# A change to a kernel

A Trainium2 kernel in raw Bass. Each change is traced through the code before it is run; then its result is given, and at the end why.

## The inputs

From the reference program:

~~~python
D_MODEL = 2048
BATCH = 1
SEQ = 256
DEPTH = 1
N_BRANCH = 4
BRANCH_WIDTH = D_MODEL // 4
LRU_WIDTH = BRANCH_WIDTH
LRU_BLOCKS = 8
LRU_BLOCK_DIM = LRU_WIDTH // LRU_BLOCKS
LRU_CONV = 4
LRU_C = 8.0
POOL_WIDTH = BRANCH_WIDTH
POOL_WINDOWS = (2, 4, 8, 16)
POOL_GROUPS = 4
POOL_GROUP_DIM = POOL_WIDTH // POOL_GROUPS
SCONV_WIDTH = BRANCH_WIDTH
SCONV_K = 3
ATTN_HEADS = 8
HEAD_DIM = BRANCH_WIDTH // ATTN_HEADS
ATTN_WIDTH = ATTN_HEADS * HEAD_DIM
Q_BLOCK = 128
D_FF = 4 * D_MODEL
EPS = 1e-6
IN_SIZES = (LRU_WIDTH, POOL_WIDTH, 3 * SCONV_WIDTH, 3 * ATTN_WIDTH, ATTN_HEADS, N_BRANCH * D_MODEL)
N_IN = sum(IN_SIZES)
HEAD_DIM_2 = 128
DIL_GROUPS = ((128, 1), (512, 4), (2048, 16))
HEADS_PER_DIL_GROUP = 4
N_HEADS_A = HEADS_PER_DIL_GROUP * len(DIL_GROUPS)
N_HEADS_B = 4
WIDTH_A = N_HEADS_A * HEAD_DIM_2
WIDTH_B = N_HEADS_B * HEAD_DIM_2
A_OUT = HEADS_PER_DIL_GROUP * HEAD_DIM_2
D_IN = 3 * WIDTH_A + 3 * WIDTH_B + 2 * D_MODEL
D_FF_2 = 5632
CONV_WIDTH = 3
def setup_inputs(seed=0):
    out = dict(first_inputs(seed))
    for name, value in second_inputs(seed + 1).items():
        if name != "x":
            out[name + "_2"] = value
    return out
def setup_inputs(seed=0):
    import zlib
    import numpy as np
    out = dict(_drawn_inputs(seed))
    spreads = {}
    factors = {'lru_br': 40.266, 'lru_bi': 28.859, 'q_norm_g': 4.137, 'k_norm_g': 4.253, 'conv_b_2': 8.0}
    for name, (base, spread) in spreads.items():
        noise = np.random.default_rng([zlib.crc32(name.encode()), seed]).standard_normal(out[name].shape)
        drawn = base * np.exp(spread * noise) if base else spread * noise
        out[name] = __import__('jax').numpy.asarray(drawn.astype(out[name].dtype))
    for name, factor in factors.items():
        out[name] = (out[name] * factor).astype(out[name].dtype)
    return out
~~~

## The kernel

This version passes the check below. Parts that the changes do not touch are left out, as marked.

~~~python
from contextlib import ExitStack
import numpy as np
import concourse.bass as bass
from concourse import mybir
F32 = mybir.dt.float32
F32R = mybir.dt.float32r
ACT = mybir.ActivationFunctionType
ALU = mybir.AluOpType
AX = mybir.AxisListType
P = 128
S = 256
D = 2048
KT = D // P
BW = 512
BT = BW // P
DFF = 8192
DFF2 = 5632
N_F = 4096
N_G = 4104
HEADS = 8
HD = 64
N_G2 = 6144
SLOTS = 4
GROUPS = 3
EPS = 1e-6
NEG = -1.0e30
RING = 4
LEAD = 3
TINY = 2.0 ** -116
HD2_SCALE = 128.0 ** -0.5
def param_columns():
    sizes = [("g_mix", 16), ("g_mlp", 16), ("g_mix_pre2", 16), ("g_mix_post2", 16), ("g_ffn_pre2", 16),
             ("g_ffn_post2", 16), ("lru_conv_w", 16), ("lru_conv_b", 4), ("lru_br", 4), ("lru_bi", 4),
             ("lru_lambda", 4), ("pool_scale", 4), ("sconv_w", 12), ("q_g", 1), ("k_g", 1), ("forget_b", 1),
             ("conv_w2", 3 * 88), ("conv_b2", 88)]
    at, cols = 0, {}
    for name, n in sizes:
        cols[name] = at
        at += n
    return cols, at
def slope(head):
    return float(np.float32(2.0) ** np.float32(-8.0 * (head + 1) / (SLOTS * GROUPS)))
def constants():
    p = np.arange(P)[:, None]
    f = np.arange(P)[None, :]
    ident = (p == f)
    ones = np.ones((P, P))
    common = np.concatenate([ident, ones], 1).astype(np.float32)
    same_head = (p // HD == f // HD)
    causal = np.where(f <= p, 0.0, NEG)
# ... lines 51 to 59 stand in the diff
        ok = (dist >= 0) & (dist % dil == 0) & (dist <= span)
        groups.append(np.where(ok, -dist, NEG))
    strict = p < f
    before01 = np.concatenate([strict, np.ones((P, P))], 1)
# ... lines 64 to 70 stand in the diff
        self.quarter, self.group, self.half = quarter, group, half
        self.piece0 = self.unit0 = self.bodies = self.copied0 = 0
        self.count0 = {}
ADDS = {
    "scaled": {"gate": [1, 1, 1, 1], "up": [1, 1], "upconv": [1, 1], "final": [1, 1]},
    "acted": {"up": [1, 1], "upconv": [1, 1], "final": [1, 1]},
    "conv_base": {"upconv": [1, 1]},
    "conv_tap": {"upconv": [2, 2]},
    "conv_done": {"upconv": [0, 1]},
    "merged": {"branch4s": [0, 0, 0, 1], "branch2s": [0, 1, 0, 1], "resid": [1, 1], "accsq": [1, 1, 1, 1]},
    "high_out": {"branch4s": [0, 0, 0, 1], "branch2s": [0, 1, 0, 1], "up": [1, 1], "resid": [1, 1],
                 "upconv": [0, 1]},
    "squared": {"resid": [1, 1], "mix": [1, 1], "accsq": [1, 1, 1, 1]},
    "sq_added": {"resid": [1, 1], "mix": [1, 1], "accsq": [1, 1, 1, 1]},
}
def folded(ph, j):
    return ph.kind.startswith("branch") or ph.kind == "ple" or last_direct(ph, j)
def last_direct(ph, j):
    return ph.name in ("w_out2_end", "ffn_down2_end") and j == ph.U - 1
def plan():
    ph = [Phase("proj", 2, 2, 4, name="proj_0"), Phase("proj", 8, 2, 4, name="proj_a"),
          Phase("proj", 6, 2, 4, name="proj_b")]
    for step, q in (("gates", 0), ("gates", 1), ("mix", 0), ("mix", 1),
                    ("gates", 2), ("mix", 2), ("gates", 3), ("mix", 3)):
        if step == "gates":
            ph.append(Phase("gate", 8, 2, 4, name=f"gates_a{q}", quarter=q))
        else:
            ph.append(Phase("branch4s" if q == 3 else "branch4", 8, 4, 1, name=f"mix_a{q}", quarter=q))
    ph.append(Phase("resid", 8, 2, 4, name="w_out"))
    for g in range(4):
        ph.append(Phase("up", 8, 2, 4, name=f"mlp_up{g}", group=g))
        ph.append(Phase("resid" if g == 3 else "accum", 8, 2, 4, name=f"mlp_down{g}", group=g))
    for h in range(2):
        ph.append(Phase("proj", 8, 2, 4, name=f"slots{h}", half=h))
        ph.append(Phase("proj", 1, 1, 4, name=f"slots{h}_end", half=h))
    ph.append(Phase("proj", 6, 2, 4, name="stick"))
    for h in range(2):
        ph.append(Phase("gate", 8, 4, 4, name=f"gates_b{h}", half=h))
        ph.append(Phase("branch2s" if h else "branch2", 8, 4, 1, name=f"mix_b{h}", half=h))
    ph.append(Phase("mix", 6, 2, 4, name="w_out2"))
    ph.append(Phase("mix", 2, 2, 4, name="w_out2_end"))
    ph.append(Phase("ple", 2, 2, 0, name="ple0", half=0))
    for g, n in enumerate((8, 8, 6)):
        ph.append(Phase("upconv", 2 * n, 2, 4, name=f"ffn_up{g}", group=g))
        if g == 2:
            ph.append(Phase("accsq", 4, 4, 3, name="ffn_down2", group=g))
            ph.append(Phase("accsq", 4, 4, 3, name="ffn_down2_end", group=g))
# ... lines 118 to 146 left out
        return buf[:, at:at + n, :]
    return buf[:, bass.ds(at, n), :]
def tile(buf, at):
    return tiles(buf, at).rearrange("p o n -> p (o n)")
def flat3(buf, t):
    return buf[:, t:t + 3, :].rearrange("p o n -> p (o n)").rearrange("p (e n) -> p e n", e=2)
def zview(buf, t):
    return buf[:, t:t + 2, :].rearrange("p o n -> p (o n)")[:, 0:3 * P]
def build(nc, A, out):
    PH = plan()
    BY = {x.name: x for x in PH}
    COL, NPAR = param_columns()
    with ExitStack() as ctx:
        def sb(name, shape, dt=F32):
            return ctx.enter_context(nc.sbuf_tensor(name, shape, dt))
        def sem(name):
            return ctx.enter_context(nc.semaphore(name))
        raw = sb("raw", [P, RING, 4 * S])
        wh = sb("w_high", [P, RING, 4 * S], F32R)
        wl = sb("w_low", [P, RING, 4 * S], F32R)
        act_a = sb("act_a", [P, KT, 2 * S], F32R)
        act_b = sb("act_b", [P, KT, 2 * S], F32R)
        G = sb("gates", [P, 32, S])
        PJ = sb("proj", [P, 34, S])
        par = sb("params", [P, NPAR])
        common = sb("common", [P, 2 * P])
        cbuf = sb("small_ops", [P, 2192])
        bcopy = sb("bcopy", [P, 2, 2, S])
        summ = sb("summ", [P, 2, 2, S])
        sqt = sb("sqt", [P, 2, 2, S])
        sqacc = sb("sqacc", [P, 2, S])
        rstd = sb("rstd", [P, S])
        rms_buf = sb("rms", [P, S])
        stat = sb("stat", [P, 84])
        wf_s = sb("w_f_split", [P, 2, KT, HEADS], F32R)
        ps = ctx.enter_context(nc.psum_tensor("ps_gemm", [P, 2, 2, 2 * S], F32))
        pm = ctx.enter_context(nc.psum_tensor("ps_small", [P, 4, 2 * S], F32))
        ident, ones = common[:, 0:P], common[:, P:2 * P]
        wr_bd = cbuf[:, 0:512].rearrange("p (c n) -> p c n", c=4)
        wi_bd = cbuf[:, 512:1024].rearrange("p (c n) -> p c n", c=4)
        pool_w = cbuf[:, 1024:1536].rearrange("p (c n) -> p c n", c=4)
        w_f = cbuf[:, 1536:1664].rearrange("p (k n) -> p k n", k=KT)
        same_head = cbuf[:, 1664:1792]
        mask3 = cbuf[:, 1792:2176]
        inv16 = cbuf[:, 2176:2192]
        dist = cbuf[:, 0:768].rearrange("p (g n) -> p g n", g=GROUPS)
# ... lines 193 to 199 stand in the diff
        def pcol(name, i=0):
            c = COL[name]
            if isinstance(i, int):
                return par[:, c + i:c + i + 1]
            return par[:, bass.ds(i + c, 1)]
        MERGE_A = ["mix_a0", "mix_a1", "gates_a2", "mix_a2", "gates_a3"]
        MERGE_B = ["mix_b0", "gates_b1"]
        raw_full = [sem(f"raw_full{s}") for s in range(RING)]
        high_ready = sem("high_ready")
        split_done = sem("split_done")
        w_used = sem("w_used")
        b_copied = sem("b_copied")
        summed = sem("summed")
        epi_done = sem("epi_done")
        step = {k: sem(k) for k in ADDS}
# ... lines 215 to 222 stand in the diff
        sq0_ready, sq0_added, hi0, lo0 = sem("sq0_ready"), sem("sq0_added"), sem("hi0"), sem("lo0")
        acc_reset, ssq_ready, rms_ready, rstd_ready = (
            sem("acc_reset"), sem("ssq_ready"), sem("rms_ready"), sem("rstd_ready"))
        act_chain, dve_chain, pool_chain = sem("act_chain"), sem("dve_chain"), sem("pool_chain")
        chain = {"act": 0, "dve": 0, "pool": 0}
        act_gate, pool_gate = sem("act_gate"), sem("pool_gate")
        zeroed, bd_zeroed = sem("zeroed"), sem("bd_zeroed")
        y_high, y_done = sem("y_high"), sem("y_done")
        wf_high, wf_low = sem("wf_high"), sem("wf_low")
        f_logits, f_biased, f_log, cum_ready, cumt_ps, cumt_ready = (
            sem(n) for n in ("f_logits", "f_biased", "f_log", "cum_ready", "cumt_ps", "cumt_ready"))
        nscale_ready, sp_exp = sem("nscale_ready"), sem("sp_exp")
        lru_base, lru_u, lru_ps, lru_act, lru_pre, lru_sqrt, lru_h = (
            sem(n) for n in ("lru_base", "lru_u", "lru_ps", "lru_act", "lru_pre", "lru_sqrt", "lru_h"))
        win_ready, pooled, pool_ps, pool_y = (sem(n) for n in ("win_ready", "pooled", "pool_ps", "pool_y"))
        sc_z, sc_base, sc_y = sem("sc_z"), sem("sc_base"), sem("sc_y")
        at_sq, at_ssq, at_rms, at_qk, at_vps, at_v = (
            sem(n) for n in ("at_sq", "at_ssq", "at_rms", "at_qk", "at_vps", "at_v"))
        at_lg, at_max, at_exp, at_ri, at_p, at_pt, at_ptc, at_o = (
            sem(n) for n in ("at_lg", "at_max", "at_exp", "at_ri", "at_p", "at_pt", "at_ptc", "at_o"))
        b_q, b_vps, b_v, b_lg, b_max, b_exp, b_ri, b_p, b_pt, b_ptc, b_o = (
            sem("b_" + n) for n in ("q", "vps", "v", "lg", "max", "exp", "ri", "p", "pt", "ptc", "o"))
        s_q, s_vps, s_v = sem("s_q"), sem("s_vps"), sem("s_v")
        s_z, s_abs, s_ln, s_lnb, s_suf, s_logw, s_w, s_o = (
            sem("s_" + n) for n in ("z", "abs", "ln", "lnb", "suf", "logw", "w", "o"))
        m_high, m_low = sem("m_high"), sem("m_low")
        p_high, p_low, in_ple, ple_ps = sem("p_high"), sem("p_low"), sem("in_ple"), sem("ple_ps")
        pn_gain, pn_t, pn_r_dve, pn_r_pool, pn_high, pn_low, pn_sq, pn_added = (
            sem("pn_" + n) for n in ("gain", "t", "r_dve", "r_pool", "high", "low", "sq", "added"))
        def rows(w):
            return w.rearrange("(t p) n -> p t n", p=P)
        W = {k: rows(A[k]) for k in ("w_in", "w_branch", "w_out", "w_mlp_up", "w_mlp_down", "w_in_2",
                                     "w_branch_a_2", "w_branch_b_2", "w_out_2", "w_up_2", "w_down_2",
                                     "w_ple_in_2", "w_ple_gate_2")}
        x_v = rows(A["x_t"])
        p_v = rows(A["p_t"])
        out_v = rows(out)
        def source(ph, i, j, s):
            u = i * ph.U + j
            n, q = ph.name, ph.quarter
            k0 = 4 * s
            if n == "proj_0":
                w, c = "w_in", u * 256
            elif n == "proj_a":
                w, c = "w_in", u * 256 + 512
            elif n == "proj_b":
                w, c = "w_in", u * 256 + 2560
# ... lines 270 to 273 left out
            elif n.startswith("gates_b"):
                w, c = "w_in_2", i * D + (N_G2 + ph.half * 1024 + j * 256)
            elif n.startswith("gates_a"):
                w, c = "w_in", i * D + (N_G + q * 512 + j * 256)
            elif n.startswith("mix_b"):
                w, c = ("w_branch_a_2", "w_branch_b_2")[j % 2], i * 512 + (ph.half * 1024 + j // 2 * 256)
            elif n.startswith("mix_a"):
                w, c, k0 = "w_branch", i * 256 + q * 512, 4 * j
# ... lines 282 to 285 left out
            elif n.startswith("ffn_up"):
                w, c = "w_up_2", i * 256 + (j * DFF2 + ph.group * D)
            elif n.startswith("mlp_up"):
                w, c = "w_mlp_up", u * 256 + ph.group * D
# ... lines 290 to 328 left out
        def threaded(eng, pending, ph, piece, stages, started=0, once=None):
# ... lines 330 to 334 left out
            first = max(ahead - 1 if ph.ppu > 1 else ahead, started)
            for u in range(started, first):
# ... lines 337 to 339 left out
            for u in range(first, ahead):
# ... lines 341 to 438 left out
        def _(sp):
            sp.sem_inc(split_done, RING)
            ng = COL["g_mlp"]
            sp.dma_start(par[:, 0:ng], A["params"][:, 0:ng]).then_inc(in_gain, 16)
# ... lines 443 to 454 left out
            for s in range(1, 4):
                x_chunk(s + 1, 4 * s, 4)
                if s == 3:
                    sp.dma_start(common[:], A["common"]).then_inc(in_common, 16)
                    sp.dma_start(par[:, ng:NPAR], A["params"][:, ng:NPAR]).then_inc(in_par, 16)
# ... lines 460 to 478 left out
        def _(pe):
# ... lines 480 to 482 left out
            def piece(ph, x_in, need, i, j, s, need_tile=None):
# ... lines 484 to 489 left out
                for k in range(4):
# ... lines 491 to 493 left out
                    first = s == 0 and k == 0
                    final = s == ph.ppu - 1 and k == 3
                    for t in range(2):
                        o = k * S + t * P
                        if folded(ph, j):
                            nc.tensor.matmul(ps[:, g, t, 0:S], wh[:, at, o:o + P], high(x),
                                             start=first, stop=False, skip_group_check=True)
                            nc.tensor.matmul(ps[:, g, t, 0:S], wh[:, at, o:o + P], x[:, S:2 * S],
                                             start=False, stop=False, skip_group_check=True)
                        else:
                            nc.tensor.matmul(ps[:, g, t, :], wh[:, at, o:o + P], x,
                                             start=first, stop=False, skip_group_check=True)
# ... lines 506 to 576 left out
            pe.wait_ge(in_common, 16)
# ... lines 578 to 580 left out
            for k in range(KT):
                nc.tensor.matmul(pm[0:HEADS, 0, 0:S], wf_s[:, 0, k, :], act_a[:, k, 0:S], start=(k == 0), stop=False)
                nc.tensor.matmul(pm[0:HEADS, 0, 0:S], wf_s[:, 0, k, :], act_a[:, k, S:2 * S], start=False,
                                 stop=False)
                last = nc.tensor.matmul(pm[0:HEADS, 0, 0:S], wf_s[:, 1, k, :], act_a[:, k, 0:S], start=False,
                                        stop=(k == KT - 1))
            last.then_inc(f_logits, 1)
            fill = straight([(BY["proj_b"], from_buf(act_a), None), (BY["gates_a0"], from_buf(act_a), None),
                             (BY["gates_a1"], from_buf(act_a), None)])
            pe.wait_ge(in_c1, 21 * 16)
            for c in range(BT):
                take(fill, 3)
                pe.wait_ge(lru_u, 3 * (c + 1))
                if c:
                    pe.wait_ge(lru_act, c)
                nc.tensor.matmul(pm[:, 1, 0:S], wr_bd[:, c, :], tile(G, 16), start=True, stop=True)
                nc.tensor.matmul(pm[:, 1, S:2 * S], wi_bd[:, c, :], tile(G, 16), start=True,
                                 stop=True).then_inc(lru_ps, 1)
                pe.wait_ge(pooled, c + 1)
                if c:
                    pe.wait_ge(pool_y, c)
                nc.tensor.matmul(pm[:, 2, 0:S], pool_w[:, c, :], tile(G, 25), start=True,
                                 stop=True).then_inc(pool_ps, 1)
                if c == 0:
                    pe.wait_ge(cum_ready, 1)
                    for q in range(2):
                        last = nc.tensor.transpose(pm[:, 0, 256 + 8 * q:264 + 8 * q],
                                                   PJ[0:HEADS, 32, q * P:q * P + P], ident[0:HEADS, 0:HEADS])
                    last.then_inc(cumt_ps, 1)
                take(fill, 3)
            pe.wait_ge(cumt_ready, 1)
            for c in range(BT):
                take(fill, 2)
                pe.wait_ge(at_sq, c + 1)
                if c:
                    pe.wait_ge(y_high, 12 + c)
                nc.tensor.matmul(pm[:, 0, :], same_head, G[:, 16:18, :].rearrange("p o n -> p (o n)"),
                                 start=True, stop=True).then_inc(at_ssq, 1)
                if c:
                    pe.wait_ge(at_max, c)
                else:
                    pe.wait_ge(lru_act, BT)
                for q in range(2):
                    last = nc.tensor.transpose(pm[:, 1, q * P:q * P + P], PJ[:, 28 + c, q * P:q * P + P], ident)
                last.then_inc(at_vps, 1)
                take(fill, 6)
                pe.wait_ge(at_qk, c + 1)
                pe.wait_ge(at_v, c + 1)
# ... lines 629 to 643 stand in the diff
                                            stop=True)
                last.then_inc(at_lg, 1)
                take(fill, 5 if c + 1 < BT else 4)
                pe.wait_ge(at_p, c + 1)
                for e in range(2):
                    for b in range(3):
                        last = nc.tensor.transpose(pm[:, 2 + e, b * P:b * P + P],
                                                   flat3(G, 26)[:, e, b * P:b * P + P], ident)
                last.then_inc(at_pt, 1)
                take(fill, 3 if c + 1 < BT else 2)
                pe.wait_ge(at_ptc, c + 1)
                for e in range(2):
                    qk = slice(HD * e, HD * e + HD)
                    pt = flat3(G, 29)[:, e]
                    nc.tensor.matmul(pm[qk, 0, 0:P], G[:, 22, qk], pt[:, 0:P], start=True, stop=True)
                    nc.tensor.matmul(pm[qk, 0, P:S], G[:, 22, qk], pt[:, P:2 * P], start=True, stop=False)
                    last = nc.tensor.matmul(pm[qk, 0, P:S], G[:, 22, P + HD * e:P + HD * e + HD], pt[:, 2 * P:3 * P],
                                            start=False, stop=True)
                last.then_inc(at_o, 1)
            take(fill)
            for q in range(4):
                if q > 1:
                    units(BY[f"gates_a{q}"], from_buf(act_a))
                def need_y(i, j, s):
                    pe.wait_ge(y_done, 16)
                units(BY[f"mix_a{q}"], lambda i, j, k: act_b[:, 4 * j + k, :], need_y)
            def after_phase(name, extra=None):
                src = BY[name]
                def need(i, j, s):
                    done = (src.unit0 + min(src.units, 2 * (s + 1))) if src.kind != "upconv" else (
                        src.unit0 + min(src.units, 4 * (s + 1)))
                    if extra:
                        extra(s)
                    pe.wait_ge(epi_done, done + 2)
                return need
            def need_m(i, j, s):
                if s < 3:
                    pe.wait_ge(m_low, 4 * (s + 1))
                else:
                    pe.wait_ge(epi_done, BY["mix_a3"].unit0 + 8 + 2)
            units(BY["w_out"], from_buf(act_a), need_m)
            for g in range(4):
                if g == 0:
                    units(BY["mlp_up0"], from_buf(act_b), after_phase("w_out"),
                          lambda: ssq(1, sq_added, BY["w_out"].count0["sq_added"] + 8 + 2))
                else:
# ... lines 690 to 694 left out
            pe.wait_ge(in_c2, 16)
# ... lines 696 to 779 left out
            def need_pn(first):
                def need(s, j, k):
                    pe.wait_ge(pn_low, first + 4 * s + k + 1)
# ... lines 783 to 800 left out
        def _(act):
            def link(ins):
                chain["act"] += 1
                ins.then_inc(act_chain, 1)
                act.wait_ge(act_chain, chain["act"])
# ... lines 806 to 817 left out
            def epilogue(ph, i, j):
# ... lines 819 to 840 left out
                elif k == "resid":
# ... lines 842 to 905 left out
            def rms(n):
# ... lines 907 to 909 left out
                nc.scalar.activation(rms_t, pm[:, 3, 0:S], ACT.Sqrt, scale=1.0 / D, bias=eps_t).then_inc(rms_ready, 1)
# ... lines 911 to 927 left out
            act.wait_ge(in_par, 16)
# ... lines 929 to 935 left out
            act.wait_ge(in_wf, 16)
            nc.scalar.copy(wf_s[:, 0], w_f).then_inc(wf_high, 1)
# ... lines 938 to 941 left out
            link(nc.scalar.activation(stat[:, 0:4], lam, ACT.Abs))
            link(nc.scalar.activation(stat[:, 4:8], stat[:, 0:4], ACT.Exp, scale=-1.0))
            nc.scalar.activation(stat[:, 8:12], stat[:, 4:8], ACT.Ln, bias=1.0).then_inc(sp_exp, 1)
            act.wait_ge(f_biased, 1)
            link(nc.scalar.activation(G[0:HEADS, 30, :], PJ[0:HEADS, 32, :], ACT.Abs))
            link(nc.scalar.activation(G[0:HEADS, 30, :], G[0:HEADS, 30, :], ACT.Exp, scale=-1.0))
            nc.scalar.activation(G[0:HEADS, 30, :], G[0:HEADS, 30, :], ACT.Ln, bias=1.0).then_inc(f_log, 1)
            act.wait_ge(nscale_ready, 1)
            for c in range(BT):
# ... lines 951 to 954 left out
                act.wait_ge(sc_z, c + 1)
# ... lines 956 to 958 left out
                act.wait_ge(lru_ps, c + 1)
# ... lines 960 to 980 left out
            for c in range(BT):
# ... lines 982 to 993 left out
                act.wait_ge(at_max, c + 1)
# ... lines 995 to 1007 left out
                take(fill, 8 if c + 1 < BT else 6)
                act.wait_ge(at_o, c + 1)
                link(nc.scalar.copy(G[:, 23, :], pm[:, 0, 0:S]))
# ... lines 1011 to 1048 left out
            for half in range(2):
                f = ((7, 11), (5, 6))[half]
                for e in range(2):
# ... lines 1052 to 1062 left out
                    link(nc.scalar.copy(PJ[:, 25, :], pm[:, 3, 0:S]))
                    nc.scalar.copy(act_a[:, h, 0:S], PJ[:, 25, :]).then_inc(y_high, 1)
            take(fill, 2)
            for h in range(SLOTS):
# ... lines 1067 to 1069 left out
                link(nc.scalar.activation(l3, z3, ACT.Abs))
                link(nc.scalar.activation(l3, l3, ACT.Exp, scale=-1.0))
# ... lines 1072 to 1078 left out
                link(nc.scalar.copy(PJ[:, 28, :], pm[:, 2, 0:S]))
# ... lines 1080 to 1083 left out
            def ple_high(half, before):
                act.wait_ge(in_p, 16)
# ... lines 1086 to 1141 left out
        def _(dve):
            def link(ins):
                chain["dve"] += 1
                ins.then_inc(dve_chain, 1)
                dve.wait_ge(dve_chain, chain["dve"])
# ... lines 1147 to 1156 left out
            def epilogue(ph, i, j):
# ... lines 1158 to 1188 left out
                if k in ("proj", "gate", "up", "upconv"):
                    dve.wait_ge(summed, n + 1 + 2)
                    r2 = rstd[:].unsqueeze(1).to_broadcast([P, 2, S])
# ... lines 1192 to 1199 left out
                if k == "resid":
# ... lines 1201 to 1301 left out
            dve.wait_ge(in_par, 16)
# ... lines 1303 to 1309 left out
            nc.vector.tensor_tensor(wf_s[:, 1], w_f, wf_s[:, 0].bitcast(F32), ALU.subtract).then_inc(wf_low, 1)
# ... lines 1311 to 1314 left out
            dve.wait_ge(in_c1, 21 * 16)
            link(nc.vector.memset(onesrow, 1.0))
            lam = par[:, COL["lru_lambda"]:COL["lru_lambda"] + 4]
            link(nc.vector.tensor_scalar(stat[:, 16:20], lam, -1.0, 0.0, ALU.mult, ALU.max))
            dve.wait_ge(sp_exp, 1)
            link(nc.vector.tensor_tensor(stat[:, 16:20], stat[:, 16:20], stat[:, 8:12], ALU.add))
# ... lines 1321 to 1323 left out
            link(nc.vector.tensor_tensor(PJ[0:HEADS, 32, :], pm[0:HEADS, 0, 0:S], rstd[0:HEADS, :], ALU.mult))
            nc.vector.tensor_scalar(PJ[0:HEADS, 32, :], PJ[0:HEADS, 32, :], par[0:HEADS, COL["forget_b"]:COL["forget_b"] + 1],
                                    None, ALU.add).then_inc(f_biased, 1)
            dve.wait_ge(f_log, 1)
            link(nc.vector.scalar_tensor_tensor(out=G[0:HEADS, 31, :], in0=PJ[0:HEADS, 32, :], scalar=0.0,
                                                in1=G[0:HEADS, 30, :], op0=ALU.min, op1=ALU.subtract))
            link(nc.vector.tensor_tensor_scan(PJ[0:HEADS, 32, :], G[0:HEADS, 12, :], G[0:HEADS, 31, :], 0.0,
                                              ALU.mult, ALU.add))
            nc.vector.tensor_scalar(PJ[0:HEADS, 33, :], PJ[0:HEADS, 32, :], -1.0, None, ALU.mult).then_inc(cum_ready, 1)
            for c in range(BT):
# ... lines 1334 to 1336 left out
                link(nc.vector.tensor_tensor(tile(G, 27), PJ[:, 12 + c, :], PJ[:, 16 + c, :], ALU.mult))
                dve.sem_inc(sc_z, 1)
# ... lines 1339 to 1352 left out
                link(nc.vector.scalar_tensor_tensor(out=pw, in0=src, scalar=1.0 / win, in1=xp, op0=ALU.mult,
                                                    op1=ALU.subtract))
                link(nc.vector.tensor_tensor(stat[:, 44:44 + win], src[:, 0:win], inv16[:, 0:win], ALU.mult))
                nc.vector.tensor_tensor(pw[:, 0:win], stat[:, 44:44 + win], xp[:, 0:win],
                                        ALU.subtract).then_inc(pooled, 1)
                take(fill, 1)
                y = tile(G, 28)
                z = tile(G, 27)
                dve.wait_ge(sc_base, c + 1)
                for tap in (1, 0):
                    sh = 2 - tap
                    link(nc.vector.scalar_tensor_tensor(out=y[:, sh:S], in0=z[:, 0:S - sh],
                                                        scalar=pcol("sconv_w", 4 * tap + c), in1=y[:, sh:S],
                                                        op0=ALU.mult, op1=ALU.add))
                nc.vector.tensor_tensor(y, y, PJ[:, 8 + c, :], ALU.mult).then_inc(sc_y, 1)
                take(fill, 1)
                dve.wait_ge(lru_pre, c + 1)
                v = tile(G, 21)
                link(nc.vector.tensor_tensor(v, tile(G, 19), tile(G, 19), ALU.mult))
                link(nc.vector.scalar_tensor_tensor(out=v, in0=v, scalar=1.0, in1=tile(G, 20), op0=ALU.add,
                                                    op1=ALU.mult))
                nc.vector.tensor_scalar(v, v, -1.0, TINY, ALU.mult, ALU.max).then_inc(lru_sqrt, 1)
                link(nc.vector.tensor_tensor(tile(G, 18), tile(G, 18), u, ALU.mult))
                take(fill, 1)
                dve.wait_ge(lru_sqrt, 2 * c + 2)
                link(nc.vector.tensor_tensor(v, v, tile(G, 18), ALU.mult))
                nc.vector.tensor_tensor_scan(tile(G, 22), tile(G, 19), v, 0.0, ALU.mult,
                                             ALU.add).then_inc(lru_h, 1)
                take(fill, 2)
                if c == 0:
                    dve.wait_ge(cumt_ps, 1)
                    nc.vector.tensor_copy(stat[:, 66:82], pm[:, 0, 256:272]).then_inc(cumt_ready, 1)
                for b, src in ((0, 22), (1, 26), (2, 28)):
                    dve.wait_ge(y_high, 3 * c + b + 1)
                    low(act_b[:, 4 * b + c:4 * b + c + 1, :], G[:, src:src + 1, :], y_done)
            dve.wait_ge(cumt_ready, 1)
            for c in range(BT):
                dve.wait_ge(y_done, 12 + c)
                take(fill, 2)
                dve.wait_ge(at_vps, c + 1)
                nc.vector.tensor_copy(G[:, 22, :], pm[:, 1, 0:S]).then_inc(at_v, 1)
                dve.wait_ge(at_rms, c + 1)
                rr = G[:, 18:20, :].rearrange("p o n -> p (o n)")
                link(nc.vector.reciprocal(rr, rr))
                nc.vector.scalar_tensor_tensor(out=G[:, 20, :], in0=PJ[:, 20 + c, :], scalar=stat[:, 20:21],
                                               in1=G[:, 18, :], op0=ALU.mult, op1=ALU.mult)
                nc.vector.scalar_tensor_tensor(out=G[:, 21, :], in0=PJ[:, 24 + c, :], scalar=pcol("k_g"),
                                               in1=G[:, 19, :], op0=ALU.mult, op1=ALU.mult).then_inc(at_qk, 1)
# ... lines 1401 to 1408 stand in the diff
                                                   scalar=stat[:, 66 + h:67 + h], in1=mn[:, e, 0:P],
                                                   op0=ALU.add, op1=ALU.add)
                    last = nc.vector.scalar_tensor_tensor(out=sv[:, e, P:3 * P], in0=pm[:, 2 + e, P:3 * P],
                                                          scalar=stat[:, 74 + h:75 + h], in1=mn[:, e, P:3 * P],
                                                          op0=ALU.add, op1=ALU.add)
                link(last)
                nc.vector.reduce_max(stat[:, 32:34], sv[:, :, 0:P], AX.X)
                link(nc.vector.reduce_max(stat[:, 34:36], sv[:, :, P:3 * P], AX.X))
                nc.vector.tensor_scalar(stat[:, 36:40], stat[:, 32:36], -1.0, None, ALU.mult).then_inc(at_max, 1)
                dve.wait_ge(at_exp, c + 1)
                nc.vector.reciprocal(stat[:, 60:64], stat[:, 40:44]).then_inc(at_ri, 1)
                take(fill, 5 if c + 1 < BT else 4)
                dve.wait_ge(at_pt, c + 1)
                nc.vector.tensor_copy(pt, pm[:, 2:4, 0:3 * P]).then_inc(at_ptc, 1)
                take(fill, 3 if c + 1 < BT else 2)
                dve.wait_ge(y_high, 12 + c + 1)
                low(act_b[:, 12 + c:13 + c, :], G[:, 23:24, :], y_done)
            take(fill)
            pend = ended.pop()
            def merge_phases(names, pend, buf, first, n):
                pend = phases(names, pend, LEAD)
                def merged_low():
                    for t in range(n):
                        dve.wait_ge(m_high, first + t + 1)
                        low(buf[:, t:t + 1, :], PJ[:, 16 + t:17 + t, :], m_low)
                return one(pend, BY[names[-1].replace("gates", "mix")], False, merged_low)
            pend = merge_phases(MERGE_A, pend, act_a, 0, 12)
            pend = phases(["w_out"], pend)
            pieces(BY["mlp_up0"], 0, 0)
            pend()
            pend = skip_first(BY["mlp_up0"], lambda: recip(1))
            pend = phases(["mlp_down0", "mlp_up1", "mlp_down1", "mlp_up2", "mlp_down2", "mlp_up3", "mlp_down3"], pend)
            pieces(BY["slots0"], 0, 0)
            pend()
            pend = skip_first(BY["slots0"], lambda: recip(2))
            pend = phases(["slots0_end"], pend)
            dve.wait_ge(in_c2, 16)
            ended = []
            fill = fed(pend, [BY[x] for x in ("slots1", "slots1_end", "stick", "gates_b0")], piece, epilogue, ended,
                       BY["mix_b0"])
            take(fill, 4)
            for half in range(2):
                f = ((4, 3, 7, 4), (3, 2, 4, 2))[half]
                dve.wait_ge(epi_done, BY[f"slots{half}_end"].unit0 + 1 + 2)
                for e in range(2):
                    h = 2 * half + e
                    if h:
# ... lines 1456 to 1471 left out
                    link(last)
                    nc.vector.tensor_reduce(stat[:, 32:33], probs(0), AX.XY, ALU.max)
                    link(nc.vector.tensor_reduce(stat[:, 33:34], probs(1), AX.XY, ALU.max))
# ... lines 1475 to 1492 left out
            for h in range(SLOTS):
# ... lines 1494 to 1499 left out
                link(nc.vector.scalar_tensor_tensor(out=l3, in0=z3, scalar=0.0, in1=l3, op0=ALU.max, op1=ALU.add))
# ... lines 1501 to 1505 left out
                link(nc.vector.tensor_tensor(z3, z3, l3, ALU.add))
                nc.vector.tensor_tensor(z3[:, 0:S], z3[:, 0:S], before_neg, ALU.add)
                link(nc.vector.tensor_tensor(z3[:, S:3 * P], z3[:, S:3 * P], before_neg[:, 0:P], ALU.add))
# ... lines 1509 to 1527 left out
            def post_norm(n, half, gain):
                r2 = rstd[:].unsqueeze(1).to_broadcast([P, 2, S])
# ... lines 1530 to 1567 left out
                if gain:
                    dve.wait_ge(pn_sq, 4)
                    link(nc.vector.tensor_tensor(G[:, 24:28, :], G[:, 24:28, :], G[:, 28:32, :], ALU.add))
# ... lines 1571 to 1593 left out
        def _(pool):
            def link(ins):
                chain["pool"] += 1
                ins.then_inc(pool_chain, 1)
                pool.wait_ge(pool_chain, chain["pool"])
# ... lines 1599 to 1603 left out
            def epilogue(ph, i, j):
# ... lines 1605 to 1616 left out
                elif k == "resid":
# ... lines 1618 to 1648 left out
                    v = after("squared", ph, i, j)
                    pool.wait_ge(sq_added, v + 1)
                    add_square(g, squared, v, sq_added)
                elif k == "final":
                    pool.wait_ge(scaled, after("scaled", ph, i, j))
                    d = tiles(PJ, t0, 2)
                    pool.wait_ge(epi_done, n + 2)
                    apart()
                    nc.gpsimd.tensor_tensor(d, d, s2, ALU.add).then_inc(epi_done, 1)
            def run(name):
                ph = BY[name]
                def body(i):
                    for j in range(ph.U):
                        epilogue(ph, i, j)
                over(pool, body, 0, ph.bodies)
            def reset(n):
                if n:
                    pool.wait_ge(ssq_ready, n)
                nc.gpsimd.memset(sqacc[:], 0.0).then_inc(acc_reset, 1)
                pool.wait_ge(acc_reset, n + 1)
            pool.sem_inc(sq_added, 2)
            reset(0)
            for b in range(8):
                if b:
                    pool.wait_ge(sq0_added, b)
                pool.wait_ge(sq0_ready, b // 2 + 1)
                nc.gpsimd.tensor_tensor(sqacc[:], sqacc[:], tiles(G, 16 + 2 * b, 2), ALU.add).then_inc(sq0_added, 1)
            nc.gpsimd.memset(cbuf[:, 0:1024], 0.0).then_inc(bd_zeroed, 1)
            pool.wait_ge(bd_zeroed, 1)
            pool.dma_start(w_f, rows(A["w_in"])[:, :, N_F:N_F + HEADS]).then_inc(in_wf, 16)
            pool.dma_start(cbuf[:, 1664:2192], A["first"]).then_inc(in_c1, 16)
            for c in range(BT):
                pool.dma_start(pool_w[:, c, :], A["pool_w"][c]).then_inc(in_c1, 16)
                for e in range(2):
                    hs = slice(HD * e, HD * e + HD)
                    pool.dma_start(wr_bd[hs, c, hs], A["lru_wr"][2 * c + e]).then_inc(in_c1, 16)
                    pool.dma_start(wi_bd[hs, c, hs], A["lru_wi"][2 * c + e]).then_inc(in_c1, 16)
            pool.wait_ge(epi_done, BY["proj_b"].unit0 + 2)
            for c in range(BT):
                if c:
                    pool.wait_ge(pooled, c)
                src = PJ[:, 4 + c, :]
                for m in range(c + 1):
                    sh = 1 << m
                    dst = tile(G, 23 + m % 2)
                    nc.gpsimd.tensor_copy(dst[:, 0:sh], src[:, 0:sh])
# ... lines 1695 to 1702 stand in the diff
                run(f"mix_a{q}")
                if q == 1:
                    pool.wait_ge(epi_done, BY["mix_a1"].unit0 + 8 + 2)
                    pool.dma_start(resid, x_v).then_inc(in_resid, 16)
            reset(1)
            pool.wait_ge(in_resid, 16)
            run("w_out")
            reset(2)
            for g in range(4):
                run(f"mlp_down{g}")
            pool.wait_ge(y_done, 24)
            pool.dma_start(PJ[:, 32:34, :], p_v).then_inc(in_p, 16)
            for half in range(2):
                run(f"mix_b{half}")
            def load_ple(half):
                w = A["w_ple_in_2"].rearrange("(k p) n -> p k n", p=P)
                pool.dma_start(ple_raw.rearrange("p (k n) -> p k n", k=2),
                               w[:, :, 1024 * half:1024 * half + 1024]).then_inc(in_ple, 16)
            pool.wait_ge(epi_done, BY["mix_b1"].unit0 + 8 + 2)
            load_ple(0)
            reset(3)
            run("w_out2")
            run("w_out2_end")
            def add(b, half):
                pool.wait_ge(pn_t, 8 * half + b + 1)
                d = PJ[:, 2 * b:2 * b + 2, :]
                nc.gpsimd.tensor_tensor(d, d, G[:, 16 + 2 * b:18 + 2 * b, :], ALU.add).then_inc(pn_r_pool, 1)
            add(1, 0)
            add(2, 0)
            pool.wait_ge(ssq_ready, 4)
            pool.wait_ge(pn_sq, 1)
            nc.gpsimd.tensor_tensor(sqacc[:], G[:, 16:18, :], G[:, 18:20, :], ALU.add).then_inc(acc_reset, 1)
            add(4, 0)
            add(5, 0)
            pool.wait_ge(pn_sq, 2)
            pool.wait_ge(acc_reset, 5)
            link(nc.gpsimd.tensor_tensor(sqacc[:], sqacc[:], G[:, 20:22, :], ALU.add))
            add(7, 0)
            nc.gpsimd.tensor_tensor(sqacc[:], sqacc[:], G[:, 22:24, :], ALU.add).then_inc(pn_added, 1)
            reset(5)
            load_ple(1)
            run("ffn_down1")
            run("ffn_down2")
            run("ffn_down2_end")
            for b in ADD_POOL:
                add(b, 1)
            run("ple_gate")
def kernel(**inputs):
    import concourse.bacc as _bacc
    from concourse.bass_utils import run_bass_kernel_spmd as _run
    a = {k: np.asarray(v) for k, v in inputs.items()}
    cols, npar = param_columns()
    def columns(v):
        v = v.reshape(-1, v.shape[-1] // P, P)
        return v.transpose(2, 0, 1).reshape(P, -1)
    fb = np.zeros((P, 1), np.float32)
    fb[0:HEADS, 0] = a["forget_b"][0]
    params = np.concatenate(
        [columns(a[k]) for k in ("norm_mix_g", "norm_mlp_g", "g_mix_pre_2", "g_mix_post_2", "g_ffn_pre_2",
                                 "g_ffn_post_2")]
        + [columns(a["lru_conv_w"][0]), columns(a["lru_conv_b"]), columns(a["lru_br"]), columns(a["lru_bi"]),
# ... lines 1764 to 1773 stand in the diff
              "w_down_2", "w_ple_in_2", "w_ple_gate_2"):
        arrays[k] = a[k][0]
# ... lines 1776 to 1781 stand in the diff
    return np.ascontiguousarray(np.asarray(r.results[0]["out_t"]).T)[None]
~~~

## The check

Each version is built for the chip and then run in the instruction-level simulator with its race detector on. The run must end, and the outputs must be finite and agree with the reference within bounds. A version can fail by a data race, a semaphore race, a deadlock, NaN or inf, wrong values, a read of memory that it has not written, or a refusal by the build. The simulator fills memory that was never written with NaN and refuses most reads of bytes that still belong to an earlier tile.

## Change 1, to the kernel above

~~~diff
--- before.py
+++ after.py
@@ -51,9 +51,6 @@
     mask3 = np.concatenate([causal, np.zeros((P, P)), causal], 1)
     inv = np.broadcast_to(1.0 / (np.arange(16) + 1.0), (P, 16))
     first = np.concatenate([same_head, mask3, inv], 1).astype(np.float32)
-    sel = np.zeros((HEADS, HEADS, P), np.float32)
-    for h in range(HEADS):
-        sel[h, h] = 1.0
     dist = (P + p) - np.arange(2 * P)[None, :]
     groups = []
     for span, dil in ((128, 1), (512, 4), (2048, 16)):
@@ -64,7 +61,7 @@
     before_neg = np.where(before01 > 0, 0.0, NEG)
     later = (p > f)
     second = np.concatenate(groups + [before01, before_neg, later], 1).astype(np.float32)
-    return common, first, sel.reshape(HEADS, HEADS * P), second
+    return common, first, second
 class Phase:
     def __init__(self, kind, units, U, ppu, name, quarter=0, group=0, half=0):
         self.kind, self.units, self.U, self.ppu, self.name = kind, units, U, ppu, name
@@ -193,7 +190,6 @@
         before01 = cbuf[:, 768:1024]
         before_neg = cbuf[:, 1024:1280]
         later = cbuf[:, 1280:1408]
-        sel_t = cbuf[0:HEADS, 0:1024].rearrange("p (h n) -> p h n", h=HEADS)
         onesrow = G[:, 12, :]
         resid = PJ[:, 0:KT, :]
         merged_m = PJ[:, KT:2 * KT, :]
@@ -215,8 +211,9 @@
         scaled, acted, conv_base = step["scaled"], step["acted"], step["conv_base"]
         conv_tap, conv_done = step["conv_tap"], step["conv_done"]
         merged, high_out, squared, sq_added = step["merged"], step["high_out"], step["squared"], step["sq_added"]
-        in_par, in_common, in_c1, in_wf, in_sel, in_c2, in_p, in_resid = (
-            sem("in_" + n) for n in ("params", "common", "consts1", "w_f", "selectors", "consts2", "p", "resid"))
+        in_par, in_common, in_c1, in_wf, in_cum, in_c2, in_p, in_resid = (
+            sem("in_" + n) for n in ("params", "common", "consts1", "w_f", "cumulated", "consts2", "p", "resid"))
+        cum_out = sem("cum_out")
         in_x = [sem(f"in_x{b}") for b in range(5)]
         in_gain = sem("in_gain")
         stored = sem("stored")
@@ -629,15 +626,9 @@
                 if c:
                     pe.wait_ge(at_ptc, c)
                 else:
-                    pe.wait_ge(in_sel, 16)
                     pe.wait_ge(pool_y, BT)
                     pe.wait_ge(rms_ready, 1)
                 for e in range(2):
-                    h = 2 * c + e
-                    nc.tensor.matmul(pm[:, 1 - e, 0:P], sel_t[:, h, :], PJ[0:HEADS, 33, 0:P],
-                                     start=True, stop=True)
-                    nc.tensor.matmul(pm[:, 1 - e, P:3 * P], sel_t[:, h, :], PJ[0:HEADS, 33, :],
-                                     start=True, stop=True)
                     qk = slice(HD * e, HD * e + HD)
                     nc.tensor.matmul(pm[:, 2 + e, 0:P], G[qk, 20, 0:P], G[qk, 21, 0:P], start=True, stop=True)
                     last = nc.tensor.matmul(pm[:, 2 + e, P:3 * P], G[qk, 20, P:S], G[qk, 21, :], start=True,
@@ -1401,8 +1392,12 @@
                 take(fill, 6)
                 mn, sv, pt = flat3(G, 23), flat3(G, 26), flat3(G, 29)
                 dve.wait_ge(at_lg, c + 1)
-                nc.vector.tensor_tensor(mn[:, 0], pm[:, 1, 0:3 * P], mask3, ALU.add)
-                link(nc.vector.tensor_tensor(mn[:, 1], pm[:, 0, 0:3 * P], mask3, ALU.add))
+                dve.wait_ge(in_cum, 2 * 16 * (c + 1))
+                for e in range(2):
+                    row = PJ[:, 16 + 2 * (c % 2) + e, :]
+                    nc.vector.tensor_tensor(mn[:, e, 0:P], row[:, 0:P], mask3[:, 0:P], ALU.add)
+                    last = nc.vector.tensor_tensor(mn[:, e, P:3 * P], row, mask3[:, P:3 * P], ALU.add)
+                link(last)
                 for e in range(2):
                     h = 2 * c + e
                     nc.vector.scalar_tensor_tensor(out=sv[:, e, 0:P], in0=pm[:, 2 + e, 0:P],
@@ -1695,8 +1690,17 @@
                     link(nc.gpsimd.tensor_tensor(dst[:, sh:S], src[:, sh:S], src[:, 0:S - sh], ALU.add))
                     src = dst
                 pool.sem_inc(win_ready, 1)
-            pool.wait_ge(lru_ps, BT)
-            pool.dma_start(cbuf[0:HEADS, 0:1024], A["sel"]).then_inc(in_sel, 16)
+            pool.wait_ge(cum_ready, 1)
+            pool.dma_start(A["cum"], PJ[0:HEADS, 33, :]).then_inc(cum_out, 16)
+            pool.wait_ge(cum_out, 16)
+            pool.wait_ge(sc_z, BT)
+            for c in range(BT):
+                if c >= 2:
+                    pool.wait_ge(at_max, c - 1)
+                for e in range(2):
+                    h = 2 * c + e
+                    pool.dma_start(PJ[:, 16 + 2 * (c % 2) + e, :],
+                                   A["cum"][h:h + 1, :].to_broadcast([P, S])).then_inc(in_cum, 16)
             pool.wait_ge(y_done, 16)
             pool.dma_start(cbuf[:, 0:1408], A["second"]).then_inc(in_c2, 16)
             for q in range(4):
@@ -1764,10 +1768,10 @@
            columns(a["lru_lambda"]), columns(a["pool_scale"]), columns(a["sconv_w"][0]),
            np.concatenate([a["q_norm_g"], a["q_norm_g"]], 1).T, np.concatenate([a["k_norm_g"], a["k_norm_g"]], 1).T,
            fb, columns(a["conv_w_2"][0]), columns(a["conv_b_2"])], 1)
-    common, first, sel, second = constants()
+    common, first, second = constants()
     arrays = {
         "x_t": a["x"][0].T, "p_t": a["p_2"][0, 0].T, "params": params, "common": common, "first": first,
-        "sel": sel, "second": second, "w_in": a["w_in"][0], "w_branch": a["w_branch"][0].reshape(D, D),
+        "second": second, "w_in": a["w_in"][0], "w_branch": a["w_branch"][0].reshape(D, D),
         "lru_wr": a["lru_wr"][0], "lru_wi": a["lru_wi"][0], "pool_w": a["pool_w"][0],
     }
     for k in ("w_out", "w_mlp_up", "w_mlp_down", "w_in_2", "w_branch_a_2", "w_branch_b_2", "w_out_2", "w_up_2",
@@ -1776,6 +1780,7 @@
     arrays = {k: np.ascontiguousarray(v) for k, v in arrays.items()}
     nc = _bacc.Bacc("TRN2", target_bir_lowering=False, num_devices=1)
     A = {k: nc.dram_tensor("in_" + k, v.shape, F32, kind="ExternalInput").ap() for k, v in arrays.items()}
+    A["cum"] = nc.dram_tensor("cum_scratch", (HEADS, S), F32).ap()
     out = nc.dram_tensor("out_t", (D, S), F32, kind="ExternalOutput").ap()
     build(nc, A, out)
     r = _run(nc, [{"in_" + k: v for k, v in arrays.items()}], core_ids=[0])
~~~

### Trace

1. Hunks in order.
 - `constants()`: drops `sel`, returns three arrays.
 - `build`: drops `sel_t`, the view of `cbuf[0:8, 0:1024]`.
 - Semaphores: `in_sel` becomes `in_cum`; `cum_out` is added.
 - PE attention: drops `wait_ge(in_sel, 16)` and four selector matmuls per `c` into `pm[:, 0]` and `pm[:, 1]`.
 - DVE attention: `mn` is built from `PJ[:, 16 + 2*(c%2) + e, :]` and `mask3`, after `wait_ge(in_cum, 32*(c+1))`.
 - Pool: drops `wait_ge(lru_ps, BT)` and the `sel` load; stores `PJ[0:8, 33, :]` to DRAM, then issues eight broadcast loads into PJ slots 16 to 19.
 - Host: `sel` leaves the arrays; `A["cum"]` is a DRAM tensor of shape (8, 256).

2. Are names and shapes consistent? `constants` returns three values and the host unpacks three. No printed line still uses `sel_t` or `in_sel`. The slice `A["cum"][h:h+1, :].to_broadcast([P, S])` is a 1x256 row repeated over 128 partitions. The Trainium skill's DMA page says a source may repeat. Destination `PJ[:, 16.., :]` is [128, 256] F32, with no cast. DVE adds `row[:, 0:P]` to `mask3[:, 0:P]` (128 columns) and `row` (256) to `mask3[:, P:3*P]` (256). All operands are in SBUF and start at partition 0. Closed.

3. Is the value the same? The removed matmul for `e=0` wrote `pm[:, 1]` with row `h` of `PJ[0:HEADS, 33]`: columns 0:128 in the first block, all 256 in the next two. The new `mn[:, 0]` has row 0:128, then row 0:256. For `c=1, e=1`, `h=3` and the slot is 16+2+1=19 on both Pool and DVE. For `c=2, e=0`, `h=4` and the slot is 16 on both. The later `stat[:, 66 + h]` and `stat[:, 74 + h]` terms stay. Values agree if the bytes have landed.

4. Is the DRAM round trip ordered? DVE writes slot 33 with `.then_inc(cum_ready, 1)`. Pool runs `wait_ge(cum_ready, 1)`, stores, then `wait_ge(cum_out, 16)` with only one DMA on that semaphore. All 8x256 elements are written before any load reads them. This orders the read after the write.

5. Can the broadcast overwrite live PJ tiles? Slots 16 to 19 are read by `tile(G, 27)` = `PJ[:, 12 + c, :]` times `PJ[:, 16 + c, :]`, under `link`, with `dve.sem_inc(sc_z, 1)` after it. Pool waits `sc_z >= 4`, so all four products are done. These slots come from projection tiles: `proj_0` gives 4 tiles and `proj_a` 16, hence 0 to 19; Pool has already waited for `BY["proj_b"].unit0 + 2`. `merged_m` covers slots 16 to 31, but the mix phases follow `take(fill)` on PE, after `at_o` of the last chunk. The last DVE row read precedes `at_max` of `c=3`, hence the exponentials and that `at_o`. Some ACT lines around `sc_z` are left out; no printed line contradicts this.

6. Can a slot be overwritten before DVE has read it? For `c=2` Pool waits `at_max >= 1`, the end of chunk 0, which used slots 16 and 17. For `c=3` it waits `at_max >= 2`, the end of chunk 1, which used 18 and 19. `at_max` is posted after the linked `sv` work that consumes `mn`. The write-after-read side is closed.

7. Does a cycle arise? Pool waits `cum_ready`, `sc_z`, then `at_max` 1 and 2. DVE chunk 0 needs `in_cum` 32 and chunk 1 needs 64; both pairs are issued before any `at_max` wait. Chunk 2's pair needs only `at_max` 1, chunk 3's only 2. Then Pool waits `y_done >= 16` as earlier. DVE's LRU loop needs Pool's `win_ready`, all posted before these waits. No cycle.

8. Did removed PE work carry needed ordering? `pm[:, 1]` transposes still wait `at_max`; PE's waits on `at_v` and `at_qk` remain. `pm[:, 0]` is rewritten by the output matmuls only after `at_ptc`, itself after `at_qk`. The removed `lru_ps` wait guarded the old `sel` write over `wr_bd`; the `second` load over `cbuf[:, 0:1408]` follows `y_done >= 16`, well past every LRU matmul. `mask3` at 1792:2176 lies outside that load. Closed.

9. Are the new DVE adds ordered among themselves and with their readers? Four adds write disjoint parts of `mn`; `link(last)` waits for the fourth. ScalarE and VectorE queues are strict FIFO, and the link waits on completion of the last one. The following operations read `mn` after it.

10. Does `wait_ge(in_cum, 32*(c+1))` name the right transfers? All eight loads raise `in_cum` by 16.
 - `c=0`: Pool issues heads 0 and 1, then, with no wait, heads 2 and 3 for `c=1`. Up to four transfers are in flight, for a possible total of 64. DVE chunk 0 waits for 32. The 32 can come from heads 0 and 1, or partly from 2 and 3.
 - `c=1`: DVE waits for 64. After `at_max` 1 Pool issues heads 4 and 5 without waiting for heads 2 and 3, so six transfers' increments can feed that count.
 - `c=2`: DVE waits for 96; heads 6 and 7 may be issued once `at_max` is 2, before heads 4 and 5 are known to have landed.
 - `c=3`: 128 is the full total, so it is exact.

11. Does queue order close this? The loads share Pool's queue. The Trainium skill's DMA page says 16 engines finish independently, each posting +1, that nothing orders DMAs across engines, and that with two DMAs in flight on one semaphore an intermediate threshold can pass before the earlier has landed. It asks for one semaphore per in-flight slot. The kernel elsewhere does that: `raw_full{s}` per ring slot and `in_x{b}` per chunk, while `in_c1` is waited only at its full 21*16. The slot reuse waits on `at_max` concern DVE reads, not the landing of earlier loads. The suspicion stays open and becomes the finding.

12. Weighing: values, DRAM ordering, the write-after-read side of slot reuse and progress hold. The fault is structural: the first `in_cum` wait of 32 can be met by increments of different transfers, on every schedule that issues chunk 1's loads early, which the code always permits. A stale read of slot 16 or 17 would be its consequence, but the ambiguous wait is what a race detector should report first. The forecast is a semaphore race on `in_cum`; the remaining doubt is whether the detector treats one Pool queue's completions as ordered.

Verdict before the run: it fails with a semaphore race (chance of passing: 24 in 100).

### Result

The version failed with a semaphore race.

~~~text
SemaphoreRace: DVE (I-17611) waits for semaphore $123 in_cumulated >= 32, which can be met by Pool (I-21868) (incremented it to 16), Pool (I-21869) (incremented it to 32) and also by Pool (I-21870) (incremented it to 48), Pool (I-21871) (incremented it to 64): on hardware the wait may pass after either.
~~~

## Trying a fix

Step 10 found this. Pool I-21868 and I-21869 are the loads of heads 0 and 1; I-21870 and I-21871 are those of heads 2 and 3. DVE's `in_cumulated` wait for 32 cannot tell them apart. Each parity of `c` needs its own count.

~~~diff
--- before.py
+++ after.py
@@ -215,4 +215,5 @@
             sem("in_" + n) for n in ("params", "common", "consts1", "w_f", "cumulated", "consts2", "p", "resid"))
         cum_out = sem("cum_out")
+        in_cums = [in_cum, sem("in_cumulated_odd")]
         in_x = [sem(f"in_x{b}") for b in range(5)]
         in_gain = sem("in_gain")
@@ -1393,5 +1394,5 @@
                 mn, sv, pt = flat3(G, 23), flat3(G, 26), flat3(G, 29)
                 dve.wait_ge(at_lg, c + 1)
-                dve.wait_ge(in_cum, 2 * 16 * (c + 1))
+                dve.wait_ge(in_cums[c % 2], 2 * 16 * (c // 2 + 1))
                 for e in range(2):
                     row = PJ[:, 16 + 2 * (c % 2) + e, :]
@@ -1701,5 +1702,5 @@
                     h = 2 * c + e
                     pool.dma_start(PJ[:, 16 + 2 * (c % 2) + e, :],
-                                   A["cum"][h:h + 1, :].to_broadcast([P, S])).then_inc(in_cum, 16)
+                                   A["cum"][h:h + 1, :].to_broadcast([P, S])).then_inc(in_cums[c % 2], 16)
             pool.wait_ge(y_done, 16)
             pool.dma_start(cbuf[:, 0:1408], A["second"]).then_inc(in_c2, 16)
~~~

Each semaphore now counts one pair of slots: 32, then 64. Chunk 2's loads follow `at_max` 1 and chunk 3's follow `at_max` 2, so their increments come after the earlier DVE wait on the same semaphore. The second waits need the full total. One more semaphore is taken; the printed declarations and number $123 suggest room. A left-out access to PJ slots 16 to 19 could still show a data race, but that seems unlikely. Chance of passing: 88 in 100.

The patched version passed the check.

The pass confirms that the two counts name their transfers in the simulator; the patched version was not run on a chip. The patch cures the fault: the loads keep their places and no wait is added, so the early issue of chunk 1's loads stays. It gives up one more semaphore. The forecast's remark on left-out accesses to slots 16 to 19 was a guess; the run reported no race there. No other printed place needs mending.

## Why change 1 failed

The deciding rule is in the Trainium skill's DMA page: a DMA's engines finish independently, so a wait for less than all that may be in flight on one semaphore can pass before the earlier transfer has landed. Before the change PE read `PJ[0:HEADS, 33, :]` directly, and the one selector load was waited for at its full 16. On a chip DVE could read old projection data from slots 16 and 17; this was not run there.

The trace in hindsight. The forecast was right. Step 10 decided it, and step 11 closed the escape through queue order. Both hold. Step 6's waits on `at_max` became useful for the repair: with one semaphore per parity they put the increments of chunks 2 and 3 after DVE's earlier wait on the same semaphore. Step 5 rested partly on left-out ACT lines, and the passing run of the patched version reported no race there. The result settles step 12's doubt: for this wait the checker does not treat the increments of these loads as ordered, although they share one Pool queue.

To carry over. When a change issues several DMAs ahead on one semaphore, look at each increment that an intermediate wait does not count. It is safe if it is ordered after that wait, or after the increments that the wait counts. If it is ordered after neither, the wait does not name its transfers, even on one queue.
